# A change to a kernel

A Trainium2 kernel in raw Bass for eight cores. Each change is traced through the code before it is run; then its result is given, and at the end why.

## The inputs

From the reference program:

~~~python
D_MODEL = 2048
BATCH = 8
SEQ = 2048
DEPTH = 2
N_A_LAYERS = DEPTH // 2
N_B_LAYERS = DEPTH - N_A_LAYERS
NH_A = 8
DK_A = D_MODEL // 2 // NH_A
DV_A = D_MODEL // NH_A
QK_A = NH_A * DK_A
V_A = NH_A * DV_A
CONV_A = 4
CHUNK = 64
A_IN_COLS = 2 * QK_A + 3 * V_A + 2 * NH_A
NH_B = 16
DH_B = 128
W_B = NH_B * DH_B
QBLOCK = 128
ALPHA = (2.0 * DEPTH) ** 0.25
BETA = (8.0 * DEPTH) ** -0.25
LN_EPS = 1e-5
kernel_name = "yoco_mlstm_stickbreaking_hybrid"
def setup_inputs(seed: int = 0) -> dict:
    key = jax.random.key(seed)
    ks = jax.random.split(key, 16)
    f32 = jnp.float32
    nrm = lambda k, shape: jax.random.normal(k, shape, f32)
    x = nrm(ks[0], (BATCH, SEQ, D_MODEL))
    a_w_in = nrm(ks[1], (N_A_LAYERS, D_MODEL, A_IN_COLS)) * D_MODEL ** -0.5
    i_bias = 0.1 * nrm(ks[2], (N_A_LAYERS, NH_A))
    f_bias = jnp.linspace(3.0, 6.0, NH_A, dtype=f32)[None, :] + 0.1 * nrm(ks[3], (N_A_LAYERS, NH_A))
    a_gate_b = jnp.concatenate([i_bias, f_bias], axis=-1)
    a_conv_w = nrm(ks[4], (N_A_LAYERS, CONV_A, 2 * QK_A)) * CONV_A ** -0.5
    a_conv_b = 0.01 * nrm(ks[5], (N_A_LAYERS, 2 * QK_A))
    a_head_g = 1.0 + 0.02 * nrm(ks[6], (N_A_LAYERS, V_A))
    a_w_out = nrm(ks[7], (N_A_LAYERS, V_A, D_MODEL)) * (V_A ** -0.5) * BETA
    a_ln_g = 1.0 + 0.02 * nrm(ks[8], (N_A_LAYERS, D_MODEL))
    a_ln_b = 0.02 * nrm(ks[9], (N_A_LAYERS, D_MODEL))
    kv_w = nrm(ks[10], (D_MODEL, 2 * W_B)) * D_MODEL ** -0.5
    b_w_in = nrm(ks[11], (N_B_LAYERS, D_MODEL, 2 * W_B)) * D_MODEL ** -0.5
    b_w_out = nrm(ks[12], (N_B_LAYERS, W_B, D_MODEL)) * (W_B ** -0.5) * BETA
    b_ln_g = 1.0 + 0.02 * nrm(ks[13], (N_B_LAYERS, D_MODEL))
    b_ln_b = 0.02 * nrm(ks[14], (N_B_LAYERS, D_MODEL))
    return {"x": x, "a_w_in": a_w_in, "a_gate_b": a_gate_b, "a_conv_w": a_conv_w, "a_conv_b": a_conv_b,
            "a_head_g": a_head_g, "a_w_out": a_w_out, "a_ln_g": a_ln_g, "a_ln_b": a_ln_b,
            "kv_w": kv_w, "b_w_in": b_w_in, "b_w_out": b_w_out, "b_ln_g": b_ln_g, "b_ln_b": b_ln_b}
~~~

## The kernel

This version passes the check below. Parts that the changes do not touch are left out, as marked.

~~~python
import contextlib
import math
import numpy as np
import concourse.bass as bass
import concourse.mybir as mybir
from concourse.bass_utils import run_bass_kernel_spmd
F32 = mybir.dt.float32
BF16 = mybir.dt.bfloat16
AF = mybir.ActivationFunctionType
ALU = mybir.AluOpType
AX = mybir.AxisListType
S = 2048
D = 2048
KC = 16
NT = 16
# ... lines 16 to 18 left out
ALPHA = (2.0 * 2) ** 0.25
# ... lines 20 to 22 left out
K = 1024
SCALE = 128.0 ** -0.5
STRETCH = [(0, (0,)), (1, (1, 0)), (2, (2, 1)), (2, (0,)), (3, (3, 2)), (3, (1, 0))]
# ... lines 26 to 29 left out
def lane(n):
    g, i = divmod(n, 4)
    h, s = divmod(g, 6)
    gq, sbs = STRETCH[s]
    diag = sbs[0] == gq
    last = (i + 1) * 128 if diag else 512
    parts = [(b, 512 * p, last if p == len(sbs) - 1 else 512) for p, b in enumerate(sbs[::-1])]
    return h, s, gq, i, diag, parts, parts[-1][1] + parts[-1][2]
FZ0 = [0]
for _n in range(NST):
    FZ0.append(FZ0[-1] + len(lane(_n)[5]))
def avs(g):
    return 10 * (g // 6) + AVN[g % 6] if g >= 0 else 0
class Plan:
    def __init__(self):
        self.ev = []
        self.qk = []
        self.qkord = {}
        self.qkbank = []
# ... lines 49 to 54 stand in the diff
        self.yst = {"A": {}, "B": {}}
        self.uses = {}
        self.gbank, self.vbank, self.slot, self.slotof = [], [], {}, {}
        self.busy, self.ring, self.slots = {}, 0, 19
        self.build()
    def e(self, *a):
        self.ev.append(a)
    def nth(self, slot):
        self.uses[slot] = self.uses.get(slot, 0) + 1
        return 16 * self.uses[slot]
    def bank(self):
        self.ring += 1
        return (self.ring - 1) % 7
    def qk_block(self, h, w, tb, first=False):
        j = len(self.qk)
        self.qk.append((h, w, tb))
        self.qkord[h, w, tb] = j
        self.qkbank.append(self.bank() if first else 3)
        for c in range(0, KC, 4):
            self.e("qk", j, c, c + 4)
            if c + 4 < KC:
                yield None
        self.e("qkx", j)
        self.pend.append(j)
        if tb == 3 and 2 <= h < NH_A - 2:
            self.pieces[:0] = [("ldqk", h + 2, w, p) for p in range(2)]
        yield None
    def flush_silu(self):
        while self.pend:
            j = self.pend.pop(0)
            self.sil.append(j)
# ... lines 86 to 90 left out
    def g_tile(self, m, first=False):
        self.gbank.append(self.bank() if first else (1, 7)[m % 2])
        for c in range(0, KC, 4):
            self.e("g", m, c, c + 4)
            if c + 4 < KC:
                yield None
        self.slot[m] = x = min(y for y in range(self.slots) if y not in self.busy)
        self.busy[x] = m
        self.slotof.setdefault(x, []).append(m)
        self.e("gx", m)
        yield None
    def v_tile(self, m, first=False):
        self.vbank.append(self.bank() if first else 2)
        for c in range(0, KC, 8):
            self.e("v", m, c, c + 8)
            if c + 8 < KC:
                yield None
        self.e("vx", m)
        yield None
    def gv_stream(self):
        for m in range(NT, NN):
            if m % NT == 0:
                self.e("hgs", m // NT)
            yield from self.g_tile(m)
            yield from self.v_tile(m)
            if m % NT == 0 and m // NT + 1 < NH_A:
                self.e("ldhg", m // NT + 1)
            if m % NT == NT - 1:
                if m // NT + 2 < NH_A:
                    self.pieces += [("ldg", m // NT + 2, p) for p in range(12)]
                if m // NT == 6:
                    self.pieces += [("ldwoa", 2, -1, p) for p in range(8)]
    def free_slots(self, low):
        return max((self.slotof[x][-1] for x in self.slotof if x >= low), default=-1) if not any(x >= low for x in self.busy) else None
    def qk_stream(self):
        for h in range(2, NH_A):
            for tb in range(4):
                for w in range(2):
                    yield from self.qk_block(h, w, tb)
        self.pieces += [("ldwoa", 3, -1, p) for p in range(8)]
    def drip(self):
        if self.pieces:
# ... lines 133 to 173 stand in the diff
        if q % 4 == 3:
# ... lines 175 to 181 stand in the diff
            self.yst[X][t, hf] = (q, f"{X}y{i}{hf}{q}", self.nth(f"{X}y{i}{hf}{q}"))
        self.e("fin", X, t, hf)
        if X == "A" and hf == 1:
# ... lines 185 to 191 stand in the diff
            xq = o["xq"] if X == "A" else o["q"]
            slot = f"{X}x{t % 3}{hf}{xq}"
            self.xld[X][t, hf] = (xq, slot, self.nth(slot))
        self.e("ldx", X, t)
    def ld_mid(self, t):
        if t < NT and t > self.midl:
            self.midl = t
            self.e("ldmid", t)
    def try_load(self):
        p = self.gst["loaded"] + 1
        if p < 8 and p // 2 <= self.gst["done"] and p - 3 <= self.gst["used"]:
            self.gst["loaded"] = p
            self.e("midg", p)
            self.try_load()
    def pull(self, X, n):
        for _ in range(n):
# ... lines 208 to 213 left out
    def proj_stream(self):
        late = None
        for h in range(NH_B):
            order = [(k, tb) for k in range(2) for tb in range(4)] + [(k, tb) for tb in range(4) for k in (2, 3)]
            if h == 0:
                order = [(0, 0), (1, 0), (0, 1), (1, 1), (0, 2), (1, 2), (0, 3), (1, 3)] + order[8:]
            elif h == NH_B - 1:
                order = [(0, 0), (1, 0), (0, 1), (1, 1), (2, 0), (3, 0), (2, 1), (3, 1),
                         (0, 2), (1, 2), (0, 3), (1, 3), (2, 2), (3, 2), (2, 3), (3, 3)]
            for x, (k, tb) in enumerate(order):
                j = len(self.pj)
                self.pj.append((h, "KQVZ"[k], tb))
                self.pjbank.append(self.pbank[j % len(self.pbank)])
                for c in range(0, KC, 4):
                    self.e("pj", j, c, c + 4)
                    if c == 0 and late is not None:
# ... lines 230 to 233 left out
                    if c + 4 < KC:
                        yield None
# ... lines 236 to 238 left out
                if k == 3:
                    self.gates.append(4 * h + tb)
# ... lines 241 to 247 left out
                if h == NH_B - 1:
# ... lines 249 to 254 left out
                    if k == 3 and tb == 2:
                        self.ldx("B", 0)
                        self.ldx("B", 1)
                    if k == 3 and tb == 3:
                        self.feeds += [("ldlnb", p) for p in range(4)]
                yield None
    def feed(self):
        if self.feeds:
            self.e(*self.feeds.pop(0))
        elif self.spare:
            self.e(*self.spare.pop(0))
    def bpull(self, n):
        for _ in range(n):
            if next(self.bstream, "end") == "end":
                self.bleft = 0
                return
            self.bleft -= 1
    def build(self):
        e = self.e
        self.out = {X: dict(banks=[1, 2, 3, 7] if X == "A" else [4, 5, 6], ev=None, fin=[], defer=False, loaded=-1,
                            maxx=0 if X == "A" else NT, q="sp", xq="pool") for X in "AB"}
        self.xtp, self.midl, self.pieces = [], -1, []
        self.gst = {"done": -1, "loaded": 1, "used": -1}
        self.live = {X: self.out_stream(X) for X in "AB"}
        self.left = {"A": 15, "B": 0}
# ... lines 280 to 282 left out
        for tb in range(4):
# ... lines 284 to 287 left out
            else:
# ... lines 289 to 291 left out
                for x, (h, w) in enumerate(heads):
                    for _ in self.qk_block(h, w, tb, True):
                        pass
                    if x:
                        was = self.pend.pop(0)
                        self.sil.append(was)
                        e("silu", was)
# ... lines 299 to 331 left out
        for n in range(NN + 1):
# ... lines 333 to 342 left out
            else:
                assert not self.pieces
                self.opfill("A", 1)
# ... lines 346 to 353 left out
            else:
                self.opfill("A", 4 if n < NN else 3)
# ... lines 356 to 368 left out
            if n >= NN - 2 and n < NN:
                self.opfill("A", 1)
            if n % 4 == 3 and (n + 5) // 4 < 32:
                e("ktr", (n + 5) // 4)
            for nb in list(woa):
                low, start = woa[nb]
                if n >= start and self.free_slots(low) is not None:
                    self.pieces += [("ldwoa", nb, self.free_slots(low), p) for p in range(8)]
                    self.slots = low
                    del woa[nb]
            if n == 120:
                self.ld_mid(0)
                self.ldx("A", 0)
            if n == 125:
                e("ldln", "A")
        e("oc", NN - 1)
        assert not woa and given == 672
        self.bleft, self.bstream, self.gates, self.feeds, self.spare = 64 * NH_B, self.proj_stream(), [], [], []
        self.pbank = [4, 5, 1, 2, 3, 6]
        self.out["A"]["banks"] = [1, 2, 3, 7, 6, 4, 5]
        self.out["A"]["maxx"] = NT
        for u in range(4):
            for p in range(4):
                e("ldwr", u, p)
                self.pull("A", 15)
        self.pull("A", 100000)
        e("xt", self.xtp.pop(0))
# ... lines 396 to 400 left out
    def cross(self):
        e = self.e
        oB = self.out["B"]
        oB["defer"], oB["q"] = True, "pool"
        cost = lambda n: 0.0031 * lane(n)[6] + 0.45
        mm = lambda cols: cols / 2400 + 0.0025
        head = sum(cost(n) for n in range(24))
        own = sum(2 * mm(w) for n in range(24) for _, _, w in lane(n)[5])
        rate = (64 * 4 * mm(512) + own) / head
        t_dve, t_pe, goal = 0.0, 0.0, 0.0
        due, mixes, stores = [], [], []
        def fill(upto):
            nonlocal t_pe
            while t_pe < upto:
                if self.bleft:
                    self.bpull(1)
                elif self.left["B"]:
                    self.opfill("B", 1)
                    self.feed()
                else:
                    break
                t_pe += 4 * mm(512)
            t_pe = max(t_pe, upto)
        def av(g, p):
            nonlocal t_pe
            e("av", g, p)
            parts = lane(4 * g + 3)[5]
# ... lines 428 to 434 stand in the diff
        def store(z):
            e("store", z)
            if z >= 60:
                self.gst["done"] = z - 60
                self.try_load()
                self.left["B"] += 64
        def fz(n):
            nonlocal t_pe
            e("fz", n)
            t_pe += sum(mm(w) for _, _, w in lane(n)[5])
        now, gated = 0, {}
        def settle():
            nonlocal stores, mixes
            for z in stores:
                store(z)
            stores = []
            while mixes and now >= mixes[0][1] and now > gated.get(mixes[0][0], now):
                mix(mixes.pop(0)[0])
        fz(0)
        for n in range(NST):
            now = n
            h, s, gq, i, diag, parts, w = lane(n)
            if n:
                e("car", n - 1)
# ... lines 459 to 465 stand in the diff
                z = self.gates.pop(0)
                gated[z] = n
                e("gate", z, n - 1)
            e("sn", n)
# ... lines 470 to 476 stand in the diff
                due += [(n // 4, p, t_dve) for p in range(len(parts))]
            fill(goal)
        e("sb", NST - 1)
        while due or mixes or stores:
            now += 1
            settle()
            self.opfill("B", 8)
            if due:
                av(*due.pop(0)[:2])
        oB["banks"] = [4, 5, 0, 1, 2, 6]
        oB["defer"], oB["q"] = False, "sp"
        self.pull("B", 100000)
SEMS = """
cst pools constants are written
iv vectors constants are written
u ACT copies of q/k blocks, three each and two in the last token block
qk PE has a q/k block in its bank
# ... lines 494 to 499 left out
g PE has an o/z tile in its bank
ge ACT has the tanh and silu of an o/z tile
gt DVE has an o/z tile's product
vp PE has a v tile in its bank
ve ACT has a v tile in VX
# ... lines 505 to 516 left out
pj PE has a cross projection block in its bank
# ... lines 518 to 531 left out
{_x}om PE has an output block in its bank
{_x}ev DVE steps of output blocks, two each
# ... lines 534 to 536 left out
{_x}fin DVE steps of half output tiles, two each
# ... lines 538 to 541 left out
        self.eng, self.sem, self.seen = eng, sem, {}
    def wait_ge(self, name, v):
        if v > self.seen.get(name, 0):
            self.seen[name] = v
            self.eng.wait_ge(self.sem(name), v)
def build():
# ... lines 548 to 550 left out
    xT_in = dt_in("xT", [4, 128, KC, 512])
    a_qk = dt_in("a_qk", [16, 128, KC, 128])
    a_qk0 = dt_in("a_qk0", [4, 128, 4, 512])
    a_hg = dt_in("a_hg", [1, D])
    a_g = dt_in("a_g", [NH_A, 128, KC, 512])
    a_v = dt_in("a_v", [NH_A, 128, KC, 256])
    a_gi = dt_in("a_gi", [128, KC, 16])
    a_par = dt_in("a_par", [128, 80])
    a_gate_b = dt_in("a_gate_b", [1, 16])
    a_wo = dt_in("a_wo", [4, 128, KC, 512])
    a_ln_g = dt_in("a_ln_g", [1, D])
    a_ln_b = dt_in("a_ln_b", [1, D])
    b_wp = dt_in("b_wp", [64, 128, KC, 128])
    b_wo = dt_in("b_wo", [4, 128, KC, 512])
# ... lines 565 to 567 left out
    mid_a = nc.dram_tensor("mid_a", [NT, 128, KC, 128], BF16).ap()
    mid_b = nc.dram_tensor("mid_b", [8, 128, KC, 256], BF16).ap()
    plan = Plan()
    with contextlib.ExitStack() as es:
        M = es.enter_context(nc.sbuf_tensor("M", [128, 207 * 512], BF16))
        PS = [es.enter_context(nc.psum_tensor(f"PS{i}", [128, 512], F32)) for i in range(8)]
        sems = {}
        def sem(name):
            if name not in sems:
                sems[name] = es.enter_context(nc.semaphore("s_" + name))
            return sems[name]
# ... lines 579 to 581 left out
        def mv(lo, cols, dt=BF16):
            nb = cols * (2 if dt == BF16 else 4)
            ap = M[:, lo // 2:(lo + nb) // 2]
# ... lines 585 to 593 left out
        def w16(lo, cols):
            return mv(lo, KC * cols).rearrange("p (c n) -> p c n", c=KC)
# ... lines 596 to 599 left out
        MV = [al(2, F32) for i in range(2)]
# ... lines 601 to 606 left out
        XTv = mv(0, 4 * KC * 512).rearrange("p (b c j) -> p b c j", b=4, c=KC)
# ... lines 608 to 633 left out
        WGI = al(KC * 16).rearrange("p (c n) -> p c n", c=KC)
# ... lines 635 to 665 left out
        A = [mv((105 + 2 * i) * K, 1024) for i in range(4)] + [al(1024)]
# ... lines 667 to 672 left out
        MID0 = mv(0, 2 * KC * 256).rearrange("p (b c n) -> p b c n", b=2, c=KC)
        SCR = {"A": [[mv(lo, D // 2, F32) for lo in los] for los in
                     ((176 * K, 180 * K), (160 * K, 164 * K), (184 * K + 512, 188 * K + 512))],
               "B": [[mv(lo * K, D // 2, F32) for lo in los] for los in ((32, 36), (40, 44), (64, 79))]}
        LNG = {"A": mv(88 * K, D, F32), "B": mv(48 * K, D, F32)}
        LNB = {"A": mv(96 * K, D, F32), "B": mv(56 * K, D, F32)}
# ... lines 679 to 685 left out
        pjord = {p: j for j, p in enumerate(plan.pj)}
# ... lines 687 to 692 left out
        silord = {j: x for x, j in enumerate(plan.sil)}
# ... lines 694 to 696 left out
        def tensor():
            pe, P_ = Engine(nc.tensor, sem), nc.tensor
            held = {}
            def take(bank, kind, x):
                was, y = held.get(bank, (None, 0))
                held[bank] = (kind, x)
                if was == "qk":
                    pe.wait_ge("u", ucum[y + 1])
                elif was == "ca":
                    pe.wait_ge("ca", y)
                elif was == "g":
                    pe.wait_ge("ge", y + 1)
                elif was == "v":
                    pe.wait_ge("ve", y + 1)
                elif was == "sc":
                    pe.wait_ge("stm", y + 1)
                elif was == "num":
                    pe.wait_ge("oa", 6 * y + 5)
# ... lines 715 to 721 stand in the diff
                    else:
                        pe.wait_ge("pk", kqvs[y])
                elif was == "fz":
                    pe.wait_ge("us", y + 1)
                elif was == "mix":
                    pe.wait_ge("mx", y + 1)
            def xt_in(tb, c):
                pe.wait_ge(f"d_xt{c // 4 % 2}" if tb == 0 else f"d_xt{c // 8}", 16 * (c // 8 + 1) if tb == 0 else 32 + 16 * tb)
            def qk(j, lo, hi):
                h, w, tb = plan.qk[j]
                s = (2 * h + w) % 4
                bank = plan.qkbank[j]
                if lo == 0:
                    take(bank, "qk", j)
                    if h >= 2:
                        pe.wait_ge(f"d_wqk{s}", 32 * (h // 2))
                for c in range(lo, hi):
# ... lines 739 to 741 left out
                    mm = P_.matmul(PS[bank][:, :], lhsT=WQK[s][:, c, :], rhs=XTv[:, tb, c, :],
                                   start=(c == 0), stop=(c == KC - 1))
                if hi == KC:
                    mm.then_inc(sem("qk"), 1)
            def gif(tb):
                pe.wait_ge("d_wgi", 16)
                for t in range(4 * tb, 4 * tb + 4):
                    for c in range(KC):
                        xt_in(tb, c)
                        mm = P_.matmul(PS[7][:, t * 16:(t + 1) * 16],
                                       lhsT=XTv[:, tb, c, (t % 4) * 128:(t % 4 + 1) * 128],
                                       rhs=WGI[:, c, :], start=(c == 0), stop=(c == KC - 1))
# ... lines 754 to 771 left out
            def g(m, lo, hi):
                h, t = m // NT, m % NT
                bank = plan.gbank[m]
                if lo == 0:
                    take(bank, "g", m)
                    if h:
                        pe.wait_ge(f"d_wag{h % 2}", 128 * ((h + 1) // 2))
                for c in range(lo, hi):
                    if h == 0:
                        pe.wait_ge(f"d_g0{c // 4 % 2}", 16 * (c // 8 + 1))
                    mm = P_.matmul(PS[bank][:, :], lhsT=XTv[:, t // 4, c, (t % 4) * 128:(t % 4 + 1) * 128],
                                   rhs=WAG[h % 2][:, c, :], start=(c == 0), stop=(c == KC - 1))
                if hi == KC:
                    mm.then_inc(sem("g"), 1)
            def v(m, lo, hi):
                h, t = m // NT, m % NT
                bank = plan.vbank[m]
                if lo == 0:
                    take(bank, "v", m)
                    if h:
                        pe.wait_ge(f"d_wav{h % 2}", 64 * ((h + 1) // 2))
                for c in range(lo, hi):
                    if h == 0:
                        pe.wait_ge(f"d_v0{c // 8}", 16)
                    mm = P_.matmul(PS[bank][:, 0:256], lhsT=XTv[:, t // 4, c, (t % 4) * 128:(t % 4 + 1) * 128],
                                   rhs=WAV[h % 2][:, c, :], start=(c == 0), stop=(c == KC - 1))
                if hi == KC:
# ... lines 799 to 804 left out
                P_.matmul(PS[0][:, 0:128], lhsT=KT[:, b, sl], rhs=QT[:, b, sl], start=True, stop=True).then_inc(sem("sc"), 1)
            def st(n):
                h, t, b, sl, col = blk(n)
                nb = 4 + n % 2
                take(nb, "num", n)
                pe.wait_ge("stm", n + 1)
                pe.wait_ge("ve", n + 1)
                pe.wait_ge("iv", 2)
                mm = P_.matmul(PS[nb][:, 0:257], lhsT=STM[n % 2], rhs=VX[plan.slot[n]], start=True, stop=(t == 0))
                if t > 0:
                    pe.wait_ge("cb", sts(n - 1))
                    mm = P_.matmul(PS[nb][:, 0:257], lhsT=QT[:, b, sl], rhs=CB, start=False, stop=True)
                mm.then_inc(sem("num"), 1)
                if t < NT - 1:
                    take(6, "st", n)
                    pe.wait_ge("kp", n + 1)
# ... lines 821 to 827 stand in the diff
                        pe.wait_ge(f"d_midl{t % 2}", 16 * (t // 2 + 1))
                        pe.wait_ge(f"d_woa{nb}", 128)
                    else:
                        pe.wait_ge(f"d_midg{t // 2 % 3}", 16 * (t // 6 + 1) + (64 if t // 2 % 3 < 2 else 0))
                        pe.wait_ge("mx", 61)
                for c in range(lo, hi):
                    if X == "A":
# ... lines 835 to 841 stand in the diff
                        lhsT = MIDG[t // 2 % 3][:, c, (t % 2) * 128:(t % 2 + 1) * 128]
                        rhs = WOB[4 * nb + c // 4][:, c % 4, :]
                    mm = P_.matmul(PS[bank][:, :], lhsT=lhsT, rhs=rhs, start=(c == 0), stop=(c == KC - 1))
                if hi == KC:
                    mm.then_inc(sem(X + "om"), 1)
            def pj(j, lo, hi):
                h, kind, tb = plan.pj[j]
                u = 4 * h + "KQVZ".index(kind)
                bank = plan.pjbank[j]
                if lo == 0:
                    take(bank, "pj", j)
                    pe.wait_ge(f"d_wr{u % 4}", 64 * (u // 4 + 1))
                    for p in range(2):
                        pe.wait_ge(f"d_x1t{p}", 16 * (2 * tb + 2))
                for c in range(lo, hi):
                    mm = P_.matmul(PS[bank][:, :], lhsT=WR[u % 4][:, c, :], rhs=XTv[:, tb, c, :],
                                   start=(c == 0), stop=(c == KC - 1))
                if hi == KC:
                    mm.then_inc(sem("pj"), 1)
            def fz(n):
                h, _, gq, i, diag, parts, w = lane(n)
                pe.wait_ge("pk", kqvs[pjord[h, "Q", gq]])
                for p, (b, lo, wp) in enumerate(parts):
# ... lines 865 to 867 left out
                    P_.matmul(PS[f % 3][:, 0:wp], lhsT=QTb[gq][h % 2][:, i * 128:(i + 1) * 128],
                              rhs=KTb[b][h % 2][:, 0:wp], start=True, stop=True).then_inc(sem("zf"), 1)
            def av(g, p):
                h, s, gq, _, diag, parts, _ = lane(4 * g + 3)
                z, b = 4 * h + gq, parts[p][0]
                bank = (3, 7)[z % 2]
                first, own = p == 0 and s != 3 and s != 5, diag and p == len(parts) - 1
                if first:
                    take(bank, "mix", z)
# ... lines 877 to 879 left out
                for j in range(4):
                    f0 = j * 128 if own else 0
                    mm = P_.matmul(PS[bank][:, f0:512], lhsT=VVb[b][h % 2][:, j, :], rhs=AT[:, ATJ[s] + 4 * p + j, f0:512],
# ... lines 883 to 885 left out
            own = dict(qk=qk, gif=gif, gate2=gate2, gate3=gate3, gate4=gate4, gate5=gate5, g=g, v=v, sc=sc,
                       st=st, om=om, pj=pj, fz=fz, av=av)
            for name, *a in plan.ev:
                if name in own:
                    own[name](*a)
        def scalar():
            ac, A_ = Engine(nc.scalar, sem), nc.scalar
            def qkx(j):
                h, w, tb = plan.qk[j]
                bank, u, hl = plan.qkbank[j], j % 2, (2 * h + w) % 4
# ... lines 896 to 903 left out
                A_.copy(out=UB[u][:, 3:515], in_=PS[bank][:, :]).then_inc(sem("u"), 1)
                if tb < 3:
                    ac.wait_ge("u", ucum[j] + 1)
                    A_.copy(out=HALO[:, hl, :], in_=PS[bank][:, 509:512]).then_inc(sem("u"), 1)
# ... lines 908 to 932 left out
            def vx(m):
# ... lines 934 to 937 left out
                elif y >= 0:
                    ac.wait_ge("num", y + 1)
                A_.copy(out=VX[x][:, 0:256], in_=PS[plan.vbank[m]][:, 0:256]).then_inc(sem("ve"), 1)
# ... lines 941 to 960 left out
            def norm(X, t):
                p = t % 2
                if X == "B" and t == NT - 1:
                    return
                ac.wait_ge(X + "nrs", 2 * t + 2)
                for hf in range(2):
                    seg = SCR[X][t % 3][hf]
                    A_.activation(out=seg, in_=seg, func=AF.Identity, bias=LS[p][:, 3:4],
                                  scale=LS[p][:, 1:2]).then_inc(sem(X + "xn"), 1)
            def fin(X, t, hf):
                if X == "A":
# ... lines 972 to 975 left out
                    A_.copy(out=XB[t % 2][:, hf * 1024:(hf + 1) * 1024], in_=SCR[X][t % 3][hf]).then_inc(sem("Axb"), 1)
            def px(j):
                h, kind, tb = plan.pj[j]
                bank = plan.pjbank[j]
# ... lines 980 to 982 left out
                if kind == "Z":
                    z = 4 * h + tb
                    ac.wait_ge("mx", z - NSZ + 1)
                    A_.activation(out=SZ[z % NSZ], in_=PS[bank][:, :], func=AF.Sigmoid)
                    ac.wait_ge("sz", z)
                    A_.copy(out=ZC, in_=PS[bank][:, :]).then_inc(sem("sg"), 1)
                elif kind == "V":
# ... lines 990 to 992 left out
                    A_.copy(out=VT[tb % 2], in_=PS[bank][:, :]).then_inc(sem("pk"), 1)
                elif kind == "K":
                    ac.wait_ge("zf", 40 * (h - 1))
                    A_.copy(out=KTb[tb][h % 2], in_=PS[bank][:, :]).then_inc(sem("pk"), 1)
                else:
                    ac.wait_ge("zf", 40 * (h - 1) + (4, 12, 24, 0)[tb])
                    A_.copy(out=QTb[tb][h % 2], in_=PS[bank][:, :]).then_inc(sem("pk"), 1)
            def fz(n):
                parts, w = lane(n)[5:]
                for p, (b, lo, wp) in enumerate(parts):
# ... lines 1003 to 1007 left out
            def car(n):
                s, gq, i = lane(n)[1:4]
                w = lane(n)[6]
                if s in (2, 4):
                    ac.wait_ge("sn", n + 1)
                    A_.copy(out=CAR[gq - 2][:, i:i + 1], in_=P[n % 2][:, 1024 - w:1025 - w]).then_inc(sem("car"), 1)
            def crossinit():
                ac.wait_ge("ci", 3)
            own = dict(qkx=qkx, silu=silu, gate1=gate1, gate5=gate5, gx=gx, vx=vx, kp=kp, st=st, ob=ob, norm=norm,
                       fin=fin, px=px, fz=fz, car=car, crossinit=crossinit)
            for name, *a in plan.ev:
                if name in own:
                    own[name](*a)
        def vector():
# ... lines 1022 to 1032 left out
            def qkx(j):
# ... lines 1034 to 1040 left out
                V.tensor_scalar(out=ACC[u], in0=UB[u][:, 3:515], scalar1=wk(3), scalar2=PRT[:, 64 + ch:65 + ch],
                                op0=ALU.mult, op1=ALU.add).then_inc(sem("acc"), 1)
                for x, k in enumerate((2, 1, 0)):
                    ve.wait_ge("acc", 4 * j + 1 + x)
                    V.scalar_tensor_tensor(out=ACC[u], in0=UB[u][:, k:k + 512], scalar=wk(k), in1=ACC[u],
                                           op0=ALU.mult, op1=ALU.add).then_inc(sem("acc"), 1)
# ... lines 1047 to 1062 left out
            def gate4():
# ... lines 1064 to 1066 left out
                V.tensor_scalar(out=hv(SD0)[:, :, 2:17], in0=th(PS[7][0:1, 128:256])[:, :, 0:15],
                                scalar1=-1.0, scalar2=None, op0=ALU.mult).then_inc(sem("cv"), 1)
# ... lines 1069 to 1075 left out
                V.tensor_tensor(out=ROW[:, 3, :], in0=ROW[:, 3, :], in1=ROW[:, 2, :], op=ALU.subtract).then_inc(sem("cv"), 1)
            def gate5():
                ve.wait_ge("cp", 6)
                ve.wait_ge("ca", 2)
                V.tensor_tensor(out=TMP, in0=AA, in1=PS[7][:, 0:128], op=ALU.subtract).then_inc(sem("cv"), 1)
                V.tensor_tensor(out=BP, in0=BP, in1=PS[7][:, 0:128], op=ALU.subtract).then_inc(sem("cv"), 1)
                ve.wait_ge("ca", 4)
                V.tensor_scalar(out=FL, in0=FL, scalar1=1e18, scalar2=None, op0=ALU.min).then_inc(sem("cv"), 1)
            def gx(m):
                p, x = m % 2, plan.slot[m]
                ve.wait_ge("ge", m + 1)
                V.scalar_tensor_tensor(out=GT[x], in0=GT[x], scalar=1.0, in1=GZ[p],
                                       op0=ALU.add, op1=ALU.mult).then_inc(sem("gt"), 1)
            def sc(n):
# ... lines 1090 to 1093 left out
                V.scalar_tensor_tensor(out=STM[n % 2], in0=PS[0][:, 0:128], scalar=WW[:, col:col + 1],
                                       in1=MASKC, op0=ALU.mult, op1=ALU.mult).then_inc(sem("stm"), 1)
            def st(n):
# ... lines 1097 to 1103 left out
                else:
                    ve.wait_ge("ca", 5)
                    ve.wait_ge("c32", sts(n) - 1)
                    V.scalar_tensor_tensor(out=C32, in0=C32, scalar=DB[:, col:col + 1], in1=PS[6][:, 0:257],
                                           op0=ALU.mult, op1=ALU.add).then_inc(sem("c32"), 1)
            def oa(n):
                h, t, b, sl, col = blk(n)
                p, nb = n % 2, 4 + n % 2
                ss = lambda i: SS[p][:, i:i + 1]
                ve.wait_ge("num", n + 1)
                V.bn_stats(out=BST[p], in_=PS[nb][:, 0:256]).then_inc(sem("oa"), 1)
                ve.wait_ge("cv", 14)
                V.tensor_scalar(out=ss(4), in0=PS[nb][:, 256:257], scalar1=-1.0, scalar2=FL[:, col:col + 1],
                                op0=ALU.mult, op1=ALU.max).then_inc(sem("oa"), 1)
                ve.wait_ge("oa", 6 * n + 2)
                V.tensor_scalar(out=ss(0), in0=PS[nb][:, 256:257], scalar1=ss(4), scalar2=RT_EPS,
                                op0=ALU.max, op1=ALU.mult).then_inc(sem("oa"), 1)
                V.bn_aggr(out=BMV[p], in_=BST[p]).then_inc(sem("oa"), 1)
                ve.wait_ge("oa", 6 * n + 4)
                ve.wait_ge("mk", n - 1)
                ve.wait_ge("gm", n + 1)
                V.scalar_tensor_tensor(out=HB[p], in0=PS[nb][:, 0:256], scalar=BMV[p][:, 0:1], in1=GT[plan.slot[n]],
                                       op0=ALU.subtract, op1=ALU.mult).then_inc(sem("oa"), 1)
# ... lines 1127 to 1145 stand in the diff
                V.tensor_scalar(out=ls(2), in0=MV[p][:, 0:1], scalar1=-1.0, scalar2=None, op0=ALU.mult)
                V.tensor_scalar(out=ls(0), in0=MV[p][:, 1:2], scalar1=LN_EPS, scalar2=None, op0=ALU.add).then_inc(sem(X + "nm"), 1)
            def fin(X, t, hf):
                f = 2 * t + hf
# ... lines 1150 to 1160 stand in the diff
                                               op0=ALU.mult, op1=ALU.add).then_inc(sem("Bfin"), 1)
                    return
                ve.wait_ge(X + "xn", f + 1)
                ve.wait_ge(f"d_{X}ln", 32 if X == "A" else 64)
                V.tensor_tensor(out=seg, in0=seg, in1=LNG[X][:, hs], op=ALU.mult).then_inc(sem(X + "fin"), 1)
                ve.wait_ge(X + "fin", 2 * f + 1)
                V.tensor_tensor(out=seg, in0=seg, in1=LNB[X][:, hs], op=ALU.add).then_inc(sem(X + "fin"), 1)
            def crossinit():
                for q in range(NT):
                    for hf in range(2):
                        _, slot, v = plan.yst["A"][q, hf]
                        ve.wait_ge("d_" + slot, v)
                for p in range(2):
                    ve.wait_ge(f"d_x1t{p}", 128)
                ve.wait_ge("Axb", 32)
                V.memset(ZZ, 0.0)
# ... lines 1177 to 1183 left out
            def cars(n):
                h, s = divmod(n // 4, 6)
                return 8 * h + (0, 0, n % 4 + 1, 4, n % 4 + 5, 8)[s]
            def sn(n):
                h, s, gq, i, diag, parts, w = lane(n)
# ... lines 1189 to 1191 left out
                else:
                    ve.wait_ge("car", cars(n - 4))
                    init, d1 = CAR[gq - 2][:, i:i + 1], ZZ[:, 0:1].broadcast_to([128, w + 1])
# ... lines 1195 to 1198 left out
                V.tensor_tensor_scan(out=rev(P[n % 2], 1024 - w, 1025), data0=rev(U[n % 2], 1024 - w, 1025), data1=d1,
                                     initial=init, op0=ALU.mult, op1=ALU.max).then_inc(sem("sn"), 1)
            def sb(n):
# ... lines 1202 to 1204 left out
                V.tensor_tensor(out=A[n % NA][:, 0:w], in0=P[n % 2][:, 1025 - w:1025], in1=P[n % 2][:, 1024 - w:1024],
                                op=ALU.subtract).then_inc(sem("sb"), 1)
            def mix(z):
                h, gq = divmod(z, 4)
                ve.wait_ge("av", avs(6 * h + (0, 1, 3, 5)[gq]))
                ve.wait_ge("sz", z + 1)
                if h == NH_B - 1 and gq == 0:
# ... lines 1212 to 1217 left out
                V.tensor_tensor(out=dst, in0=two(PS[(3, 7)[z % 2]][:, :]), in1=two(SZ[z % NSZ][:, :]), op=ALU.mult).then_inc(sem("mx"), 1)
            own = dict(qkx=qkx, gate1=gate1, gate2=gate2, gate3=gate3, gate4=gate4, gate5=gate5, gx=gx, sc=sc, st=st,
                       oa=oa, ev=ev, norm=norm, fin=fin, crossinit=crossinit, sn=sn, sb=sb, mix=mix)
            for name, *a in plan.ev:
                if name in own:
                    own[name](*a)
        def load_x(q, X, t):
            for hf in range(2):
                _, slot, v = plan.xld[X][t, hf]
                if t >= 3:
                    _, yslot, yv = plan.yst[X][t - 3, hf]
                    q.wait_ge("d_" + yslot, yv)
                    if X == "A":
                        q.wait_ge("Axb", 2 * (t - 3) + hf + 1)
                if X == "B":
                    q.wait_ge("pj", pjord[NH_B - 1, "Z", 2] + 1)
                    if t == 2:
                        q.wait_ge("zf", 40 * (NH_B - 1))
                        q.wait_ge("av", 10 * (NH_B - 1))
                        for tb in range(4):
                            q.wait_ge(f"d_vt{tb}", 256)
                    _, yslot, yv = plan.yst["A"][t, hf]
                    q.wait_ge("d_" + yslot, yv)
                elif t == 0:
                    q.wait_ge("silu", 64)
                elif t <= 2:
                    q.wait_ge("num", NN)
                    q.wait_ge("oa", 6 * NN)
                    q.wait_ge("mk", NN)
                    q.wait_ge("gt", NN)
                    q.wait_ge("st", sts(NN - 1))
                q.eng.dma_start(out=SCR[X][t % 3][hf], in_=(x_in if X == "A" else y_out)[t * 128:(t + 1) * 128, hf * 1024:(hf + 1) * 1024]).then_inc(sem("d_" + slot), 16)
        def store_y(q, X, t, hf):
# ... lines 1251 to 1257 stand in the diff
            q.wait_ge(X + "fin", 2 * (2 * t + hf) + 2)
            if X == "B":
                _, xslot, xv = plan.xld["B"][t, hf]
                q.wait_ge("d_" + xslot, xv)
            q.eng.dma_start(out=y_out[t * 128:(t + 1) * 128, hf * 1024:(hf + 1) * 1024], in_=SCR[X][t % 3][hf]).then_inc(sem("d_" + slot), 16)
        def gpsimd():
            po, G = Engine(nc.gpsimd, sem), nc.gpsimd
            G.memset(ONE32, 1.0).then_inc(sem("cst"), 1)
            po.wait_ge("cst", 1)
            G.affine_select(out=ID32, in_=ONE32, pattern=[[1, 128]], compare_op=ALU.is_equal, fill=0.0, base=0,
                            channel_multiplier=-1).then_inc(sem("cst"), 1)
            G.affine_select(out=MASKC, in_=ONE32, pattern=[[1, 128]], compare_op=ALU.is_ge, fill=0.0, base=0,
                            channel_multiplier=-1).then_inc(sem("cst"), 1)
            def ldqk(h, w, p):
                s, c = (2 * h + w) % 4, slice(8 * p, 8 * p + 8)
                po.wait_ge("qk", plan.qkord[h - 2, w, 3] + 1)
# ... lines 1274 to 1287 left out
            WQ0 = mv(112 * K, 4 * KC * 128).rearrange("p (s n) -> p s n", s=4)
# ... lines 1289 to 1315 left out
            def hgs(h):
                po.wait_ge(f"d_hg{h % 2}", 16 * (h // 2 + 1))
                G.tensor_scalar(out=HGR[h % 2], in0=HGR[h % 2], scalar1=0.5, scalar2=None, op0=ALU.mult).then_inc(sem("hg"), 1)
            def gx(m):
# ... lines 1320 to 1322 left out
                G.tensor_tensor(out=GT[x], in0=GT[x], in1=HGR[h % 2], op=ALU.mult).then_inc(sem("gm"), 1)
# ... lines 1324 to 1328 left out
            def ldwoa(nb, n, p):
                if nb == 0:
# ... lines 1331 to 1333 left out
                if nb < 2:
# ... lines 1335 to 1337 left out
                elif nb == 3:
                    po.wait_ge("qk", 64)
                elif nb == 2:
                    po.wait_ge("g", 112)
                c = slice(2 * p, 2 * p + 2)
                G.dma_start(out=WOA[nb][:, c, :], in_=a_wo[nb][:, c, :]).then_inc(sem(f"d_woa{nb}"), 16)
            def norm(X, t):
# ... lines 1345 to 1348 left out
                G.tensor_tensor(out=LS[p][:, 3:4], in0=LS[p][:, 2:3], in1=LS[p][:, 1:2], op=ALU.mult).then_inc(sem(X + "nrs"), 1)
# ... lines 1350 to 1363 left out
            def gate(z, after):
                po.wait_ge("sg", z + 1)
                po.wait_ge("sb", after)
                G.tensor_tensor(out=SZ[z % NSZ], in0=SZ[z % NSZ], in1=ZC, op=ALU.mult).then_inc(sem("sz"), 1)
            def ldwob(i, p):
                nb, q = i // 4, i % 4
                if i < 11:
                    po.wait_ge("ci", 3)
                    po.wait_ge("Aom", 64)
                    G.dma_start(out=WOB[i][:, p, :], in_=b_wo[nb][:, q * 4 + p, :]).then_inc(sem("d_wob0"), 16)
                else:
                    po.wait_ge("pj", pjord[(NH_B - 1, "Z", 1) if i == 15 else (NH_B - 1, "KQVZ"[i - 11], 3)] + 1)
                    G.dma_start(out=WOB[i][:, p, :], in_=b_wo[nb][:, q * 4 + p, :]).then_inc(sem(f"d_wob{nb}"), 16)
            def stored(g, hs):
                for h in hs:
                    z = 4 * h + g
                    po.wait_ge(f"d_ms{z % 3}", 16 * (ms_before(z) + 1))
            def ldlnb(p):
                po.wait_ge("pj", len(plan.pj))
                hs = slice(1024 * (p % 2), 1024 * (p % 2) + 1024)
                G.dma_start(out=(LNG, LNB)[p // 2]["B"][:, hs], in_=(b_ln_g, b_ln_b)[p // 2][:, hs].partition_broadcast(128)).then_inc(sem("d_Bln"), 16)
# ... lines 1385 to 1403 left out
            def ldx(X, t):
                if plan.xld[X][t, 0][0] == "pool":
                    load_x(po, X, t)
            def fin(X, t, hf):
                if plan.yst[X][t, hf][0] == "pool":
                    store_y(po, X, t, hf)
            own = dict(hgs=hgs, gx=gx, oa=oa, ldg=ldg, ldqk=ldqk, ldwoa=ldwoa, norm=norm, ldwr=ldwr, gate=gate, ldwob=ldwob, preload=preload, ldlnb=ldlnb,
                       midg=midg, ldx=ldx, ldmid=ldmid, fin=fin)
            for name, *a in plan.ev:
                if name in own:
                    own[name](*a)
        def sync():
# ... lines 1416 to 1436 left out
            def ldx(X, t):
                if plan.xld[X][t, 0][0] == "sp":
                    load_x(sp, X, t)
            def ldln(X):
                sp.wait_ge("g", NN)
                Q.dma_start(out=LNG[X], in_=a_ln_g.partition_broadcast(128)).then_inc(sem(f"d_{X}ln"), 16)
                Q.dma_start(out=LNB[X], in_=a_ln_b.partition_broadcast(128)).then_inc(sem(f"d_{X}ln"), 16)
            def fin(X, t, hf):
                if plan.yst[X][t, hf][0] == "sp":
# ... lines 1446 to 1457 left out
            def sb(n):
# ... lines 1459 to 1461 left out
                Q.dma_start_transpose(out=AT[:, ATJ[s]:ATJ[s] + w // 128, i * 128:(i + 1) * 128], in_=A[n % NA][:, 0:w]).then_inc(sem(f"d_tr{n % NA}"), 16)
            def store(z):
                h, gq = divmod(z, 4)
                if h == NH_B - 1 and gq == 0:
                    return
                sp.wait_ge("mx", z + 1)
                Q.dma_start(out=mid_b[2 * gq:2 * gq + 2, :, h, :].rearrange("b p n -> p b n"),
                            in_=MS[z % 3].rearrange("p (b n) -> p b n", b=2)).then_inc(sem(f"d_ms{z % 3}"), 16)
            own = dict(ldhg=ldhg, ktr=ktr, mt=mt, oc=oc, ldx=ldx, ldln=ldln, fin=fin, xt=xt, vt=vt, sb=sb, store=store)
            for name, *a in plan.ev:
                if name in own:
                    own[name](*a)
            for X in "AB":
                for t in range(NT):
                    for hf in range(2):
                        _, slot, v = plan.yst[X][t, hf]
# ... lines 1478 to 1489 left out
def _tiles(w, n):
    k, cols = w.shape
    return np.ascontiguousarray(w.reshape(KC, 128, cols // n, n).transpose(2, 1, 0, 3))
def kernel(**inputs):
# ... lines 1494 to 1524 left out
    for i in range(8):
        xt = np.ascontiguousarray(x[i].reshape(4, 512, KC, 128).transpose(0, 3, 2, 1))
        maps.append(dict(w, x=np.ascontiguousarray(x[i]), xT=xt))
    res = run_bass_kernel_spmd(nc, maps, core_ids=list(range(8)))
    return np.stack([r["y"] for r in res.results], axis=0)
~~~

## The check

Each version is built for the chip and then run in the instruction-level simulator with its race detector on. The run must end, and the outputs must be finite and agree with the reference within bounds. A version can fail by a data race, a semaphore race, a deadlock, NaN or inf, wrong values, a read of memory that it has not written, or a refusal by the build. The simulator fills memory that was never written with NaN and refuses most reads of bytes that still belong to an earlier tile. The race detector takes semaphore waits and drains, with what follows from them, as order. Queue order serves between TensorE's matmuls and transposes, except in the row-tile case below; on another engine it does not order a compute instruction's write after an earlier compute instruction's read, whatever the distance. It also counts as data races, when nothing orders them, two engines on one PSUM bank and 32-partition quadrant, reads included; two matmuls from different row tiles of one tiling mode into one bank and quadrant; and two Pool instructions in which different Q7 cores both read or both write the same 16 partitions, the cores being counted from each operand's start partition. A wait on an engine's compute instruction covers its earlier compute instructions. Most reads of SBUF or PSUM bytes last written under another tensor's name are refused, padding included.

## Change 1, to the kernel above

~~~diff
--- before.py
+++ after.py
@@ -49,6 +49,7 @@
         self.sil = []
         self.pend = []
         self.ombank = {"A": [], "B": []}
+        self.ompos = {"A": {}, "B": {}}
         self.pj = []
         self.pjbank = []
         self.xld = {"A": {}, "B": {}}
@@ -133,41 +134,41 @@
             self.e(*self.pieces.pop(0))
     def out_stream(self, X):
         o = self.out[X]
-        for t in range(NT):
-            self.ldx(X, t)
-            self.e("needmid", X, t)
-            if X == "A":
-                self.ld_mid(t)
-                self.ld_mid(t + 1)
-            elif t % 2 == 0:
-                self.gst["used"] = t // 2 - 1
-                self.try_load()
-            if X == "B" or t == 0:
+        order = [divmod(q, 4) for q in range(4 * NT)]
+        if X == "B":
+            order[:8] = [(0, 0), (0, 1), (0, 2), (1, 0), (1, 1), (1, 2), (0, 3), (1, 3)]
+        for pos, (t, nb) in enumerate(order):
+            if nb == 0:
+                self.ldx(X, t)
+                if X == "A":
+                    self.ld_mid(t)
+                    self.ld_mid(t + 1)
+                elif t % 2 == 0:
+                    self.gst["used"] = t // 2 - 1
+                    self.try_load()
+                if X == "B" or t == 0:
+                    self.ldx(X, t + 1)
+            self.ompos[X][4 * t + nb] = pos
+            self.ombank[X].append(o["banks"][pos % len(o["banks"])])
+            for c in range(0, KC, 4):
+                self.e("om", X, 4 * t + nb, c, c + 4)
+                if c + 4 < KC:
+                    yield None
+            was, o["ev"] = o["ev"], 4 * t + nb
+            if was is not None:
+                self.evict(X, was)
+            if not o["defer"]:
+                self.evict(X, 4 * t + nb)
+                o["ev"] = None
+            if o["fin"] and (nb in ((0, 1) if X == "B" and t == NT - 1 else (1, 2)) or len(o["fin"]) > 2):
+                self.finish(X, *o["fin"].pop(0))
+            if X == "A" and nb == 0 or X == "B":
                 self.ldx(X, t + 1)
-            for nb in range(4):
-                q = 4 * t + nb
-                self.ombank[X].append(o["banks"][q % len(o["banks"])])
-                for c in range(0, KC, 4):
-                    self.e("om", X, q, c, c + 4)
-                    if c + 4 < KC:
-                        yield None
-                was, o["ev"] = o["ev"], q
-                if was is not None:
-                    self.evict(X, was)
-                if not o["defer"]:
-                    self.evict(X, q)
-                    o["ev"] = None
-                if nb in ((0, 1) if X == "B" and t == NT - 1 else (1, 2)) and o["fin"]:
+            if nb >= 2 and X == "B" or nb == 2 and t == 0:
+                self.ldx(X, t + 2)
+            if pos == 4 * NT - 1:
+                while o["fin"]:
                     self.finish(X, *o["fin"].pop(0))
-                if X == "A" and nb == 0:
-                    self.ldx(X, t + 1)
-                if nb == 2 and (X == "B" or t == 0):
-                    self.ldx(X, t + 2)
-                if nb < 3:
-                    yield None
-            if t == NT - 1:
-                for f in o["fin"]:
-                    self.finish(X, *f)
             yield None
     def evict(self, X, q):
         self.e("ev", X, q)
@@ -175,7 +176,7 @@
             if X == "A" and self.xtp:
                 self.e("xt", self.xtp.pop(0))
             self.e("norm", X, q // 4)
-            self.out[X]["fin"] = [(q // 4, 0), (q // 4, 1)]
+            self.out[X]["fin"] += [(q // 4, 0), (q // 4, 1)]
     def finish(self, X, t, hf):
         i, q = t % 3, self.out[X]["q"]
         for _ in range(2 if X == "B" and t == NT - 1 else 1):
@@ -185,7 +186,7 @@
             self.xtp.append(t)
     def ldx(self, X, t):
         o = self.out[X]
-        if t >= NT or t <= o["loaded"] or t > o["maxx"]:
+        if t >= NT or t <= o["loaded"] or t > o["maxx"] or X == "B" and t >= 3 and (t - 3, 1) not in self.yst["B"]:
             return
         o["loaded"] = t
         for hf in range(2):
@@ -428,7 +429,7 @@
             h, s, gq = lane(4 * g)[:3]
             t_pe += sum(mm(w) for w in ((128, 256, 384, 512) if parts[p][0] == gq else (512,) * 4))
             if p == len(parts) - 1 and AVN[s] in (1, 3, 6, 10):
-                mixes.append((4 * h + gq, now + 2))
+                mixes.append((4 * h + gq, now + (2 if self.bleft else 1)))
         def mix(z):
             e("mix", z)
             stores.append(z)
@@ -459,7 +460,7 @@
             if n + 1 < NST:
                 fz(n + 1)
             settle()
-            goal += cost(n) * (rate if self.bleft else 3.2)
+            goal += cost(n) * (rate if self.bleft else 3.9)
             first = t_pe
             fill(first + (goal - first) / 2)
             if self.gates and w >= 512:
@@ -470,7 +471,7 @@
             if n:
                 e("sb", n - 1)
             for _ in range(2):
-                if due and t_dve - due[0][2] > 9.0:
+                if due and t_dve - due[0][2] > (9.0 if self.bleft else 4.0):
                     av(*due.pop(0)[:2])
             t_dve += cost(n)
             if i == 3:
@@ -715,7 +716,7 @@
                 elif was == "st":
                     pe.wait_ge("c32", sts(y))
                 elif was in ("omA", "omB"):
-                    pe.wait_ge(was[2] + "ev", 2 * y + 1)
+                    pe.wait_ge(was[2] + "ev", 2 * plan.ompos[was[2]][y] + 1)
                 elif was == "pj":
                     if plan.pj[y][1] == "Z":
                         pe.wait_ge("sg", zs_[y])
@@ -821,7 +822,7 @@
                     P_.matmul(PS[6][:, 0:257], lhsT=KP[n % 2], rhs=VX[plan.slot[n]], start=True, stop=True).then_inc(sem("st"), 1)
             def om(X, q, lo, hi):
                 t, nb = q // 4, q % 4
-                bank = plan.ombank[X][q]
+                bank = plan.ombank[X][plan.ompos[X][q]]
                 if lo == 0:
                     take(bank, "om" + X, q)
                     if X == "A":
@@ -835,7 +836,7 @@
                         lhsT, rhs = MIDL[t % 2][:, c, :], WOA[nb][:, c, :]
                     else:
                         pe.wait_ge("d_wob0", 704)
-                        if nb == 2 and c >= 8:
+                        if nb == 2 and c >= 12:
                             pe.wait_ge("d_wob2", 64)
                         if nb == 3:
                             pe.wait_ge("d_wob3", 256)
@@ -1127,19 +1128,19 @@
                 V.scalar_tensor_tensor(out=ss(1), in0=ss(0), scalar=ss(0), in1=BMV[p][:, 1:2],
                                        op0=ALU.mult, op1=ALU.add).then_inc(sem("oa"), 1)
             def ev(X, q):
-                t, nb = q // 4, q % 4
+                t, nb, pos = q // 4, q % 4, plan.ompos[X][q]
                 seg = SCR[X][t % 3][nb // 2][:, (nb % 2) * 512:(nb % 2 + 1) * 512]
-                ve.wait_ge(X + "om", q + 1)
+                ve.wait_ge(X + "om", pos + 1)
                 _, slot, v = plan.xld[X][t, nb // 2]
                 ve.wait_ge("d_" + slot, v)
-                V.scalar_tensor_tensor(out=seg, in0=seg, scalar=ALPHA, in1=PS[plan.ombank[X][q]][:, :],
+                V.scalar_tensor_tensor(out=seg, in0=seg, scalar=ALPHA, in1=PS[plan.ombank[X][pos]][:, :],
                                        op0=ALU.mult, op1=ALU.add).then_inc(sem(X + "ev"), 1)
-                ve.wait_ge(X + "ev", 2 * q + 1)
+                ve.wait_ge(X + "ev", 2 * pos + 1)
                 V.bn_stats(out=STATS[t % 2][:, nb * 6:(nb + 1) * 6], in_=seg).then_inc(sem(X + "ev"), 1)
             def norm(X, t):
                 p = t % 2
                 ls = lambda i: LS[p][:, i:i + 1]
-                ve.wait_ge(X + "ev", 8 * t + 8)
+                ve.wait_ge(X + "ev", 2 * plan.ompos[X][4 * t + 3] + 2)
                 V.bn_aggr(out=MV[p], in_=STATS[p]).then_inc(sem(X + "nm"), 1)
                 ve.wait_ge(X + "nm", 2 * t + 1)
                 ve.wait_ge(X + "xn", 2 * (t - 1))
@@ -1150,11 +1151,13 @@
                 seg = SCR[X][t % 3][hf]
                 hs = slice(hf * 1024, (hf + 1) * 1024)
                 if X == "B" and t == NT - 1:
-                    ve.wait_ge("d_Bln", 64)
-                    V.scalar_tensor_tensor(out=seg, in0=seg, scalar=MV[t % 2][:, 0:1], in1=LNG[X][:, hs],
-                                           op0=ALU.subtract, op1=ALU.mult).then_inc(sem("Bfin"), 1)
-                    ve.wait_ge("Bnrs", 2 * t + 1)
-                    ve.wait_ge("Bfin", 4 * t + 3 * hf + 1)
+                    if hf == 0:
+                        ve.wait_ge("d_Bln", 64)
+                        for k in range(2):
+                            V.scalar_tensor_tensor(out=SCR[X][t % 3][k], in0=SCR[X][t % 3][k], scalar=MV[t % 2][:, 0:1],
+                                                   in1=LNG[X][:, k * 1024:(k + 1) * 1024], op0=ALU.subtract, op1=ALU.mult).then_inc(sem("Bfin"), 1)
+                        ve.wait_ge("Bnrs", 2 * t + 1)
+                    ve.wait_ge("Bfin", 4 * t + hf + 1)
                     for k in range(2):
                         ks, kb = slice(512 * k, 512 * k + 512), slice(hf * 1024 + 512 * k, hf * 1024 + 512 * k + 512)
                         V.scalar_tensor_tensor(out=seg[:, ks], in0=seg[:, ks], scalar=LS[t % 2][:, 1:2], in1=LNB[X][:, kb],
@@ -1251,7 +1254,7 @@
             _, slot, v = plan.yst[X][t, hf]
             if X == "B" and t == NT - 1:
                 for k in range(2):
-                    q.wait_ge("Bfin", 4 * t + 3 * hf + 2 + k)
+                    q.wait_ge("Bfin", 4 * t + 2 * hf + 3 + k)
                     lo = hf * 1024 + 512 * k
                     q.eng.dma_start(out=y_out[t * 128:(t + 1) * 128, lo:lo + 512], in_=SCR[X][t % 3][hf][:, 512 * k:512 * k + 512]).then_inc(sem("d_" + slot), 16)
                 return
~~~

### Trace

1. Hunks in order.
- Plan gains `ompos`, a host dict from output block q to its issue position.
- `out_stream` walks an `order` list. For B the first eight blocks become (0,0),(0,1),(0,2),(1,0),(1,1),(1,2),(0,3),(1,3). `ombank` is indexed by position, `needmid` goes, and finishes and `ldx` calls are regrouped.
- `evict` appends to `fin` instead of replacing it.
- `ldx` gets a guard on `yst["B"]`.
- Pacing: mix lag 2 or 1, rate 3.2 to 3.9, `av` age 9.0 or 4.0.
- PE: the bank release wait and the bank use `ompos`; the `d_wob2` wait moves from c>=8 to c>=12.
- DVE: `ev` and `norm` counts use positions; the last B tile's `fin` is regrouped; `store_y` has new `Bfin` counts.

2. Positions. For A, `order` is q=0..63, so `ompos` is the identity and every A value is unchanged. For B: q=0,1,2 at 0,1,2; q=4,5,6 at 3,4,5; q=3 at 6; q=7 at 7; identity from 8. PE emits `om` by position, so `Bom` reaches pos+1 at that block, matching `ve.wait_ge(X + "om", pos + 1)`. Evictions also run by position, one late while `defer` holds, so `Bev` is 2·pos+1 after the add and 2·pos+2 after `bn_stats`. This closes both `ev` waits.

3. Banks. During cross B uses 4,5,6 at pos%3. Position 3 (q=4) takes bank 4, held by q=0, and waits `Bev` >= 1. Position 6 (q=3) takes bank 4 from q=4 with `ompos` 3, waiting for 7, which is the add of position 3. Position 9 takes bank 4 from q=3 with `ompos` 6 and waits for 13. `ev` reads `ombank[X][pos]`, the bank PE wrote. When the list changes to six banks after cross, `held` still names each bank's last owner. An eviction one position late depends only on its own `om` and load, so a bank repeated at the change cannot close a cycle.

4. Yields. Old: three inside the c loop plus one per block. New: the same four. So `left["B"] += 64` still covers 16 blocks, four tiles, and the first eight blocks stay within tiles 0 and 1. `used` becomes 0 at position 8, where (2,0) starts, after all eight blocks of piece 0. The `midg` body is left out, but block counts at multiples of eight are unchanged by the permutation. `needmid` is in none of the four printed `own` dicts that would consume it, so nothing loses an event.

5. Could the append to `fin` lose or misorder a half? Deferred run: position 7 evicts q=3 and emits norm 0, giving fin=[(0,0),(0,1)]; nb is 3 and the length 2, so nothing finishes. Position 8 evicts q=7, emits norm 1, length 4: (0,0) finishes. Position 9: (0,1). Position 10: (1,0). Position 11: length 1, nb=3, none. Position 12 evicts q=11, length 3: (1,1). Positions 13 and 14: (2,0),(2,1). Order is 2t+hf throughout, so `Bxn` >= f+1 and `Bfin` >= 2f+1 hold. Positions 60 and 61 finish tile 14, and position 63 drains tile 15.

6. Does some load precede the store it depends on? `ldx("B",3)` at positions 5 to 8 is refused because (0,1) is not in `yst`. At position 9 it follows `finish(0,1)`. Tile 4 is refused until position 12, after `finish(1,1)`. Tile 5 goes at position 14, after `finish(2,1)`. Steady state: t+2 at nb=2, after both halves of t-1. No load skips a number, because t+2 becomes legal only after t+1 was, and for B `ldx(X, t + 1)` is now called at every position, ahead of `ldx(X, t + 2)`. In `load_x` each half waits on `plan.yst[X][t - 3, hf]`, which exists. If store and load are on Pool, the store event precedes the load.

7. Statistics. Tiles 0 and 1 are now open together, in `STATS[0]` and `STATS[1]`, and SCR slots 0 and 1: distinct. `norm(0)` waits `Bev` >= 2·6+2 = 14, covering q=0..3. `norm(1)` waits 16. Tile 15 waits 128, as before. Tile 2 writes `STATS[0]` from the eviction at position 9; the DVE queue gives no write-after-read order, but `ve.wait_ge(X + "nm", 2 * t + 1)` in `norm(0)` follows `bn_aggr`. `norm(2)` waits `Bxn` >= 2, tile 0's two activations, before overwriting `LS[0]`; `norm(1)` waiting for 3 covers the earlier reads of `MV[0]`. These close. Part of the Pool `norm` is left out; its printed target is `LS[p]`.

8. WOB. The operand is `WOB[4 * nb + c // 4]`. For nb=2, c=8..11 gives i=10, loaded in the i<11 branch; 11·4·16 = 704 is exactly `d_wob0`. c=12..15 gives i=11, four pieces, `d_wob2` = 64. So c>=12 is the exact boundary, and no read of i=10 is uncovered. nb=3 keeps 256.

9. Could Pool stand on a store whose weights it has not yet fetched? The first B `fin` needs `d_wob3` and `d_Bln`, fed by Pool `feed()` events, one per `opfill("B",1)` in `fill`. ldwob 11 to 15 are up to 20 pieces plus 4 for LN. The first finish was at position 5, about step 24; now it is at position 8, about step 36. The demand moves later, so the margin grows. Lines that fill `feeds` are left out; the direction is still favourable.

10. Last tile. Before it `Bfin` = 60. hf=0: two `scalar_tensor_tensor` give 61 and 62, then `Bnrs`, then a wait for 61, two adds give 63 and 64. hf=1 waits for 62, adds give 65 and 66. Stores wait 4t+2hf+3+k = 63,64,65,66. Each matches its add. The hf=1 segment is touched early, at hf=0, after `norm` waited for `Bev` 128, and MV after `Bnm` 2t+1. The gamma wait of 64 covers all four pieces. Each in-place add has its predecessor waited for.

11. Pacing, `av` age 4.0. A due item enters at n=4g+3; its `sb` is emitted at iteration n+1, before the due test. At that test the age is 0, and one cost is at most 0.0031·1024+0.45 = 3.6, so `av` comes later than its `sb`. The transposes then depend on fz up to n, all emitted earlier on PE. Does the first `av` of z block on a `mix(z-2)` emitted too late? z=61 starts at stretch 1, z=59 ended at stretch 5 of the head before: about 18 units of DVE cost between them, against 5 units of threshold change. z=62 and 60 are likewise separated by stretch 1. This closes.

12. Mix lag 1. A mix goes in `settle` of the next iteration, before `sn(n+1)`. It needs the last `av`, emitted before; PE work ahead of that `av` includes fz(n+1), whose bank needs ACT work freed by DVE steps already emitted. `mix` waits `sz`, and `now > gated` keeps the gate event earlier. The gate's `sb` count n-1 is also emitted. `mixes` is tested only at its head, so a lag of 1 behind one of 2 keeps the order.

13. Rate 3.9 only calls `opfill("B",1)` more often, bounded by `left["B"]`, which grows after the store event of z>=60. The break when nothing is left is unchanged.

14. Weighing. No printed count or bank disagrees with the new order. The riskiest access is the load of B tile 3 into SCR slot 0 while tile 0 finishes late; the guard and `q.wait_ge("d_" + yslot, yv)` close it. A residue remains in unprinted lines, chiefly the Pool `norm` and `feeds`. The forecast is a pass.

Verdict before the run: it passes the check (chance of passing: 88 in 100).

### Result

The version passed the check. It also gave the right result on a Trainium2 chip.

## Why change 1 passed

A near version deadlocked:

~~~text
DeadlockException: Deadlock detected!
simulate(): machine quiescent with 5 timeline(s) still parked — deadlock:
  Core 0: PL waits for an instruction of its own.
  Core 0: PL is stuck at I-1611 (EventSemaphore, just before kernel.py:1252): s_d_By00pool (Sem216) is 0 and must be >= 16. PL I-1627 (DMACopy, kernel.py:1265) would add 16, but comes 16 instructions after this wait, on the same engine; 3 more instructions would add to it.
[cut]
~~~

From that version to this one:

~~~diff
--- before.py
+++ after.py
@@ -163,7 +163,7 @@
             if o["fin"] and (nb in ((0, 1) if X == "B" and t == NT - 1 else (1, 2)) or len(o["fin"]) > 2):
                 self.finish(X, *o["fin"].pop(0))
-            if X == "A" and nb == 0:
+            if X == "A" and nb == 0 or X == "B":
                 self.ldx(X, t + 1)
-            if nb == 2 and (X == "B" or t == 0):
+            if nb >= 2 and X == "B" or nb == 2 and t == 0:
                 self.ldx(X, t + 2)
             if pos == 4 * NT - 1:
@@ -187,5 +187,5 @@
     def ldx(self, X, t):
         o = self.out[X]
-        if t >= NT or t <= o["loaded"] or t > o["maxx"]:
+        if t >= NT or t <= o["loaded"] or t > o["maxx"] or X == "B" and t >= 3 and (t - 3, 1) not in self.yst["B"]:
             return
         o["loaded"] = t
~~~

The first eight B blocks now interleave tiles 0 and 1, so block (1, 2) is issued at position 5. There `self.ldx(X, t + 2)` asks for tile 3, which reuses the buffers of tile 0 in `SCR[X][t % 3]`. Tile 0's last block (0, 3) is only at position 6. With deferred eviction its halves finish at positions 8 and 9.

`load_x` waits with `q.wait_ge("d_" + yslot, yv)` for the store of `yst[X][t - 3, hf]`. During cross both load and store are issued from Pool, and a queue cannot pass its own wait. So the load event must follow the store event in the plan.

`X == "B" and t >= 3 and (t - 3, 1) not in self.yst["B"]` enforces that. `finish` fills `yst` as it plans the store. Refused calls are retried by `X == "A" and nb == 0 or X == "B"` and `nb >= 2 and X == "B"`. Tile 3 is thus loaded at position 9, tile 4 at 12 and tile 5 at 14.

The near version lacked these lines. Pool stopped on `s_d_By00pool` at 0, needing 16, while the DMACopy that would add 16 came 16 instructions later on Pool. The slot name is buffer 0 (`t % 3`), half 0, and 16 is the count of its first store, tile 0's, so the wait is that of tile 3's load. The message states the cycle; the early position comes from the code.

The trace in hindsight. Step 6 decided it: it asked whether a load precedes its store and closed this with the guard, the retries and tile 3 at position 9. Its finish and load positions, built on step 5, recount correctly. Only "at positions 5 to 8" is loose: position 6 is a block of tile 0 and asks for tiles 1 and 2, so tile 3 is refused at 5, 7 and 8.

Step 4 is false in a detail: `needmid` is said to be in "none of the four printed `own` dicts". Five are printed: `tensor`, `scalar`, `vector`, `gpsimd` and `sync`. None of the five has it, so the conclusion stands.

Steps 4, 7 and 9 touched left-out lines: the `midg` body, part of Pool's `norm` and the filling of `feeds`. The pass settles these doubts for the simulator, and the chip run gave the right result.

To carry over. When blocks are reordered so that a tile finishes later, replay the plan by position and check that each load reusing a buffer is emitted after the store it waits for, above all when one queue issues both.
